# Moving the wait for the experts phase's last output stores into the combine phase

A Trainium2 kernel in raw Bass, reviewed for correctness before it was run.

## The reference

~~~python
import math
import jax
import jax.numpy as jnp
from jax import lax
import numpy as np
D_MODEL = 1024
BATCH = 1
SEQ = 512
DEPTH = 1
HEAD_DIM = 64
NSA_HEADS = 8
NSA_KV_HEADS = 2
NSA_REP = NSA_HEADS // NSA_KV_HEADS
CMP_LEN = 32
CMP_STRIDE = 16
CMP_HID = 256
SEL_LEN = 64
SEL_TOPN = 16
WINDOW = 512
SEL_FORCE = 1e4
MLA_HEADS = 8
Q_LORA = 256
KV_LORA = 128
QK_NOPE = 64
QK_ROPE = 32
V_DIM = 64
ROPE_THETA = 10000.0
N_BUCKETS = 32
MAX_DISTANCE = 2048
PEER_HEADS = 8
PEER_NKEYS = 128
PEER_EXPERTS = PEER_NKEYS * PEER_NKEYS
PEER_QDIM = 256
PEER_TOPK = 16
PEER_CHUNK = 128
Q_BLOCK = 128
EPS = 1e-6
NEG = -1e30
NSA_WIDTH = NSA_HEADS * HEAD_DIM
MLA_WIDTH = MLA_HEADS * V_DIM
KV_WIDTH = NSA_KV_HEADS * HEAD_DIM
IN_SIZES = (NSA_WIDTH,) + (KV_WIDTH,) * 6 + (3 * NSA_HEADS, Q_LORA, KV_LORA, QK_ROPE)
IN_TOTAL = NSA_WIDTH + 6 * KV_WIDTH + 3 * NSA_HEADS + Q_LORA + KV_LORA + QK_ROPE
kernel_name = "hymba_nsa_mla_peer_block"
def rmsnorm(x, g):
    xf = x.astype(jnp.float32)
    y = xf * lax.rsqrt(jnp.mean(xf * xf, axis=-1, keepdims=True) + EPS)
    return (y * g.astype(jnp.float32)).astype(x.dtype)
def split_columns(z):
    out, start = [], 0
    for size in IN_SIZES:
        out.append(z[..., start:start + size])
        start += size
    return out
def t5_bucket(dist):
    dist = jnp.maximum(dist, 0)
    max_exact = N_BUCKETS // 2
    d = jnp.maximum(dist, 1).astype(jnp.float32)
    large = max_exact + (jnp.log(d / max_exact) / math.log(MAX_DISTANCE / max_exact)
                         * (N_BUCKETS - max_exact)).astype(jnp.int32)
    return jnp.where(dist < max_exact, dist, jnp.minimum(large, N_BUCKETS - 1))
def rope(x, positions):
    half = QK_ROPE // 2
    inv = ROPE_THETA ** (-jnp.arange(half, dtype=jnp.float32) / half)
    ang = positions.astype(jnp.float32)[..., None] * inv
    if x.ndim == 4:
        ang = ang[:, :, None, :]
    cos, sin = jnp.cos(ang), jnp.sin(ang)
    xf = x.astype(jnp.float32)
    x1, x2 = xf[..., :half], xf[..., half:]
    return jnp.concatenate([x1 * cos - x2 * sin, x1 * sin + x2 * cos], axis=-1).astype(x.dtype)
def nsa_mixer(q, kc, vc, ks, vs, kw, vw, gates, cmp_pos, cmp_k_w1, cmp_k_w2, cmp_v_w1, cmp_v_w2, t5_bias):
    B, S = q.shape[0], q.shape[1]
    G, R, dh = NSA_KV_HEADS, NSA_REP, HEAD_DIM
    n_cmp = (S - CMP_LEN) // CMP_STRIDE + 1
    n_sel = S // SEL_LEN
    n_top = min(SEL_TOPN, n_sel)
    n_qb = S // Q_BLOCK
    wk = WINDOW + Q_BLOCK
    scale = dh ** -0.5
    cmp_start = jnp.arange(n_cmp) * CMP_STRIDE
    cmp_end = cmp_start + CMP_LEN - 1
    cidx = cmp_start[:, None] + jnp.arange(CMP_LEN)[None, :]
    def compress(raw, w1, w2):
        blk = raw[:, cidx] + cmp_pos[None, None, :, None, :]
        blk = jnp.moveaxis(blk, 3, 2).reshape(B, n_cmp, G, CMP_LEN * dh)
        return jax.nn.gelu(blk @ w1, approximate=False) @ w2
    k_cmp = compress(kc, cmp_k_w1, cmp_k_w2)
    v_cmp = compress(vc, cmp_v_w1, cmp_v_w2)
    sel_start = jnp.arange(n_sel) * SEL_LEN
    overlap = ((cmp_start[:, None] < sel_start[None, :] + SEL_LEN)
               & (cmp_end[:, None] >= sel_start[None, :])).astype(jnp.float32)
    ks_blk = ks.reshape(B, n_sel, SEL_LEN, G, dh).transpose(0, 3, 1, 2, 4)
    vs_blk = vs.reshape(B, n_sel, SEL_LEN, G, dh).transpose(0, 3, 1, 2, 4)
    gather_blocks = jax.vmap(jax.vmap(lambda blocks, idx: blocks[idx]))
    kw_pad = jnp.pad(kw, ((0, 0), (WINDOW, 0), (0, 0), (0, 0)))
    vw_pad = jnp.pad(vw, ((0, 0), (WINDOW, 0), (0, 0), (0, 0)))
    w_dist = WINDOW + jnp.arange(Q_BLOCK)[:, None] - jnp.arange(wk)[None, :]
    w_rel_ok = (w_dist >= 0) & (w_dist < WINDOW)
    w_bias = jnp.moveaxis(t5_bias[t5_bucket(w_dist)], -1, 0).reshape(G, R, Q_BLOCK, wk).astype(jnp.float32)
    bias_tbl = t5_bias.reshape(N_BUCKETS, G, R).astype(jnp.float32)
    g_ix = jnp.arange(G)[None, :, None, None]
    q_b = q.reshape(B, n_qb, Q_BLOCK, G, R, dh).transpose(1, 0, 3, 4, 2, 5)
    g_b = gates.reshape(B, n_qb, Q_BLOCK, G, R, 3).transpose(1, 0, 3, 4, 2, 5)
    def block(args):
        i, qi, gi = args
        t = i * Q_BLOCK + jnp.arange(Q_BLOCK)
        dist_c = t[:, None] - cmp_end[None, :]
        ok_c = dist_c >= 0
        bias_c = jnp.moveaxis(t5_bias[t5_bucket(dist_c)], -1, 0).reshape(G, R, Q_BLOCK, n_cmp).astype(jnp.float32)
        s_c = jnp.einsum('bgrqd,bkgd->bgrqk', qi, k_cmp).astype(jnp.float32) * scale + bias_c
        p_c = jax.nn.softmax(jnp.where(ok_c, s_c, NEG), axis=-1) * jnp.any(ok_c, axis=-1)[:, None]
        o_c = jnp.einsum('bgrqk,bkgd->bgrqd', p_c.astype(qi.dtype), v_cmp)
        imp = jnp.einsum('bgrqk,ks->bgqs', p_c, overlap)
        cur = t // SEL_LEN
        sid = jnp.arange(n_sel)[None, :]
        forced = (sid == 0) | (sid == cur[:, None]) | (sid == cur[:, None] - 1)
        imp = jnp.where(sid <= cur[:, None], imp + jnp.where(forced, SEL_FORCE, 0.0), NEG)
        _, sel = lax.top_k(imp, n_top)
        k_g = gather_blocks(ks_blk, sel).reshape(B, G, Q_BLOCK, n_top * SEL_LEN, dh)
        v_g = gather_blocks(vs_blk, sel).reshape(B, G, Q_BLOCK, n_top * SEL_LEN, dh)
        pos_g = (sel[..., None] * SEL_LEN + jnp.arange(SEL_LEN)).reshape(B, G, Q_BLOCK, n_top * SEL_LEN)
        dist_s = t[:, None] - pos_g
        bias_s = jnp.moveaxis(bias_tbl[t5_bucket(dist_s), g_ix], -1, 2)
        s_s = jnp.einsum('bgrqd,bgqkd->bgrqk', qi, k_g).astype(jnp.float32) * scale + bias_s
        p_s = jax.nn.softmax(jnp.where((dist_s >= 0)[:, :, None], s_s, NEG), axis=-1)
        o_s = jnp.einsum('bgrqk,bgqkd->bgrqd', p_s.astype(qi.dtype), v_g)
        k_w = lax.dynamic_slice_in_dim(kw_pad, i * Q_BLOCK, wk, axis=1)
        v_w = lax.dynamic_slice_in_dim(vw_pad, i * Q_BLOCK, wk, axis=1)
        ok_w = w_rel_ok & ((i * Q_BLOCK - WINDOW + jnp.arange(wk)) >= 0)[None, :]
        s_w = jnp.einsum('bgrqd,bkgd->bgrqk', qi, k_w).astype(jnp.float32) * scale + w_bias
        p_w = jax.nn.softmax(jnp.where(ok_w, s_w, NEG), axis=-1)
        o_w = jnp.einsum('bgrqk,bkgd->bgrqd', p_w.astype(qi.dtype), v_w)
        return gi[..., 0:1] * o_c + gi[..., 1:2] * o_s + gi[..., 2:3] * o_w
    out = lax.map(block, (jnp.arange(n_qb), q_b, g_b))
    return out.transpose(1, 0, 4, 2, 3, 5).reshape(B, S, NSA_WIDTH)
def mla_mixer(c_q, c_kv, k_rope_raw, positions, q_norm_g, w_q_up, kv_norm_g, w_kv_up):
    B, S = c_q.shape[0], c_q.shape[1]
    H = MLA_HEADS
    qh = (rmsnorm(c_q, q_norm_g) @ w_q_up).reshape(B, S, H, QK_NOPE + QK_ROPE)
    q_nope, q_rope = qh[..., :QK_NOPE], rope(qh[..., QK_NOPE:], positions)
    kv = (rmsnorm(c_kv, kv_norm_g) @ w_kv_up).reshape(B, S, H, QK_NOPE + V_DIM)
    k_nope, v = kv[..., :QK_NOPE], kv[..., QK_NOPE:]
    k_rope = rope(k_rope_raw, positions)
    scale = (QK_NOPE + QK_ROPE) ** -0.5
    n_qb = S // Q_BLOCK
    qn_b = q_nope.reshape(B, n_qb, Q_BLOCK, H, QK_NOPE).transpose(1, 0, 2, 3, 4)
    qr_b = q_rope.reshape(B, n_qb, Q_BLOCK, H, QK_ROPE).transpose(1, 0, 2, 3, 4)
    kpos = jnp.arange(S)
    def block(args):
        i, qn, qr = args
        s = (jnp.einsum('bqhd,bkhd->bhqk', qn, k_nope)
             + jnp.einsum('bqhd,bkd->bhqk', qr, k_rope)).astype(jnp.float32) * scale
        t = i * Q_BLOCK + jnp.arange(Q_BLOCK)
        p = jax.nn.softmax(jnp.where(kpos[None, :] <= t[:, None], s, NEG), axis=-1)
        return jnp.einsum('bhqk,bkhd->bqhd', p.astype(v.dtype), v)
    out = lax.map(block, (jnp.arange(n_qb), qn_b, qr_b))
    return out.transpose(1, 0, 2, 3, 4).reshape(B, S, MLA_WIDTH)
def peer_ffn(h, w_q, keys1, keys2, u, v):
    B, S, D = h.shape
    K = PEER_TOPK
    q = (h @ w_q).reshape(B, S, PEER_HEADS, 2, PEER_QDIM // 2)
    s1 = jnp.einsum('bshd,nd->bshn', q[..., 0, :], keys1).astype(jnp.float32)
    s2 = jnp.einsum('bshd,nd->bshn', q[..., 1, :], keys2).astype(jnp.float32)
    v1, i1 = lax.top_k(s1, K)
    v2, i2 = lax.top_k(s2, K)
    cand = (v1[..., :, None] + v2[..., None, :]).reshape(B, S, PEER_HEADS, K * K)
    cid = (i1[..., :, None] * PEER_NKEYS + i2[..., None, :]).reshape(B, S, PEER_HEADS, K * K)
    top, pos = lax.top_k(cand, K)
    eid = jnp.take_along_axis(cid, pos, axis=-1)
    gate = jax.nn.softmax(top, axis=-1).astype(h.dtype)
    n_ch = (B * S) // PEER_CHUNK
    h_c = h.reshape(n_ch, PEER_CHUNK, D)
    e_c = eid.reshape(n_ch, PEER_CHUNK, PEER_HEADS * K)
    g_c = gate.reshape(n_ch, PEER_CHUNK, PEER_HEADS * K)
    def chunk(args):
        hx, e, g = args
        act = jax.nn.gelu(jnp.einsum('cd,ced->ce', hx, u[e]), approximate=False)
        return jnp.einsum('ce,ced->cd', g * act, v[e])
    return lax.map(chunk, (h_c, e_c, g_c)).reshape(B, S, D)
def setup_inputs(seed: int = 0) -> dict:
    key = jax.random.key(seed)
    k = jax.random.split(key, 26)
    L = DEPTH
    def nrm(kk, shape, scale):
        return jax.random.normal(kk, shape, jnp.float32) * scale
    def gain(kk, shape):
        return 1.0 + 0.05 * jax.random.normal(kk, shape, jnp.float32)
    positions = (jnp.arange(SEQ, dtype=jnp.int32)[None, :]
                 + jax.random.randint(k[1], (BATCH, 1), 0, 4096, dtype=jnp.int32))
    return {
        "x": nrm(k[0], (BATCH, SEQ, D_MODEL), 1.0),
        "positions": positions,
        "norm1_g": gain(k[2], (L, D_MODEL)),
        "w_in": nrm(k[3], (L, D_MODEL, IN_TOTAL), D_MODEL ** -0.5),
        "cmp_pos": nrm(k[4], (L, CMP_LEN, HEAD_DIM), 0.1),
        "cmp_k_w1": nrm(k[5], (L, CMP_LEN * HEAD_DIM, CMP_HID), (CMP_LEN * HEAD_DIM) ** -0.5),
        "cmp_k_w2": nrm(k[6], (L, CMP_HID, HEAD_DIM), CMP_HID ** -0.5),
        "cmp_v_w1": nrm(k[7], (L, CMP_LEN * HEAD_DIM, CMP_HID), (CMP_LEN * HEAD_DIM) ** -0.5),
        "cmp_v_w2": nrm(k[8], (L, CMP_HID, HEAD_DIM), CMP_HID ** -0.5),
        "t5_bias": nrm(k[9], (N_BUCKETS, NSA_HEADS), 0.5),
        "q_norm_g": gain(k[10], (L, Q_LORA)),
        "w_q_up": nrm(k[11], (L, Q_LORA, MLA_HEADS * (QK_NOPE + QK_ROPE)), Q_LORA ** -0.5),
        "kv_norm_g": gain(k[12], (L, KV_LORA)),
        "w_kv_up": nrm(k[13], (L, KV_LORA, MLA_HEADS * (QK_NOPE + V_DIM)), KV_LORA ** -0.5),
        "grp_norm_nsa": gain(k[14], (L, NSA_WIDTH)),
        "grp_norm_mla": gain(k[15], (L, MLA_WIDTH)),
        "w_out": nrm(k[16], (L, NSA_WIDTH + MLA_WIDTH, D_MODEL), (NSA_WIDTH + MLA_WIDTH) ** -0.5),
        "norm2_g": gain(k[17], (L, D_MODEL)),
        "peer_wq": nrm(k[18], (L, D_MODEL, PEER_HEADS * PEER_QDIM), D_MODEL ** -0.5),
        "peer_keys1": nrm(k[19], (L, PEER_NKEYS, PEER_QDIM // 2), (PEER_QDIM // 2) ** -0.5),
        "peer_keys2": nrm(k[20], (L, PEER_NKEYS, PEER_QDIM // 2), (PEER_QDIM // 2) ** -0.5),
        "peer_u": nrm(k[21], (L, PEER_EXPERTS, D_MODEL), D_MODEL ** -0.5),
        "peer_v": nrm(k[22], (L, PEER_EXPERTS, D_MODEL), PEER_HEADS ** -0.5),
        "final_g": gain(k[23], (D_MODEL,)),
    }
def reference(x, positions, norm1_g, w_in, cmp_pos, cmp_k_w1, cmp_k_w2, cmp_v_w1, cmp_v_w2, t5_bias,
              q_norm_g, w_q_up, kv_norm_g, w_kv_up, grp_norm_nsa, grp_norm_mla, w_out, norm2_g,
              peer_wq, peer_keys1, peer_keys2, peer_u, peer_v, final_g):
    B, S, _ = x.shape
    for l in range(DEPTH):
        h = rmsnorm(x, norm1_g[l])
        cols = split_columns(h @ w_in[l])
        q, kc, vc, ks, vs, kw, vw = [c.reshape(B, S, -1, HEAD_DIM) for c in cols[:7]]
        gates = jax.nn.sigmoid(cols[7].astype(jnp.float32)).astype(x.dtype).reshape(B, S, NSA_HEADS, 3)
        c_q, c_kv, k_rope = cols[8], cols[9], cols[10]
        o_nsa = nsa_mixer(q, kc, vc, ks, vs, kw, vw, gates, cmp_pos[l], cmp_k_w1[l], cmp_k_w2[l],
                          cmp_v_w1[l], cmp_v_w2[l], t5_bias)
        o_mla = mla_mixer(c_q, c_kv, k_rope, positions, q_norm_g[l], w_q_up[l], kv_norm_g[l], w_kv_up[l])
        mixed = jnp.concatenate([rmsnorm(o_nsa, grp_norm_nsa[l]), rmsnorm(o_mla, grp_norm_mla[l])], axis=-1)
        x = x + mixed @ w_out[l]
        x = x + peer_ffn(rmsnorm(x, norm2_g[l]), peer_wq[l], peer_keys1[l], peer_keys2[l], peer_u[l], peer_v[l])
    return rmsnorm(x, final_g)
_drawn_inputs = setup_inputs
def setup_inputs(seed=0):
    import zlib
    import numpy as np
    out = dict(_drawn_inputs(seed))
    spreads = {}
    factors = {}
    for name, (base, spread) in spreads.items():
        noise = np.random.default_rng([zlib.crc32(name.encode()), seed]).standard_normal(out[name].shape)
        drawn = base * np.exp(spread * noise) if base else spread * noise
        out[name] = jnp.asarray(drawn.astype(out[name].dtype))
    for name, factor in factors.items():
        out[name] = (out[name] * factor).astype(out[name].dtype)
    return out
~~~

## The kernel before

This version passed the check below.

Parts that the change does not touch are left out, as marked.

~~~python
from contextlib import ExitStack
import numpy as np
import concourse.bass as bass
from concourse import mybir
F32 = mybir.dt.float32
F32R = mybir.dt.float32r
BF16 = mybir.dt.bfloat16
I32 = mybir.dt.int32
U32 = mybir.dt.uint32
ALU = mybir.AluOpType
ACT = mybir.ActivationFunctionType
X = mybir.AxisListType.X
P = 128
D = 1024
S = 512
QT = S // P
KD = D // P
DH = 64
HEADS = 8
GROUPS = 2
NSA_W = HEADS * DH
CMP_LEN, CMP_STRIDE, CMP_HID = 32, 16, 256
N_CMP = (S - CMP_LEN) // CMP_STRIDE + 1
LP = CMP_LEN * DH // P
HT = CMP_HID // P
Q_LORA, KV_LORA, NOPE, ROPE = 256, 128, 64, 32
HALF = ROPE // 2
QK = NOPE + ROPE
MLA_SCALE = QK ** -0.5
NSA_SCALE = DH ** -0.5
EPS = 1e-6
NEG = -1e30
BUCKETS = 32
R_CQ, R_CKV, R_VS, R_VW, R_KR, R_G = 0, 256, 384, 512, 640, 672
ROW_W = 696
C_KC, C_VC, C_KS, C_KW, C_Q = 0, 1, 2, 3, 4
N_COLS = 8
BIAS_L = 1024
BIAS_W = 896
NKEYS = 128
TOPK = 16
PH = 8
EXP_BUF = 2
TWO_PI_HI = 6.28125
TWO_PI_MID = float(np.float32(0.0019350051879882812))
TWO_PI_LO = float(2 * np.pi - 6.28125 - 0.0019350051879882812)
ROUND = 12582912.0
PI_IN = 3.1415925
# ... lines 49 to 59 left out
def project(nc, io, m, psum):
    with ExitStack() as ctx:
        sb = m.scratch().take
        def sem(name):
            return ctx.enter_context(nc.semaphore(name))
# ... lines 65 to 99 left out
        neg_ok, eye_ok, ones_ok = sem("neg_ok"), sem("eye_ok"), sem("ones_ok")
        block = ctx.enter_context(nc.Block())
        @block.sync
        def _(sp):
# ... lines 104 to 307 left out
def latents(nc, io, m, psum):
    with ExitStack() as ctx:
        sb = m.scratch().take
        def sem(name):
            return ctx.enter_context(nc.semaphore(name))
# ... lines 313 to 325 left out
        gate_e = sem("gate_e")
        block = ctx.enter_context(nc.Block())
        @block.scalar
        def _(act):
# ... lines 330 to 425 left out
def attend(nc, io, m, psum):
# ... lines 427 to 432 left out
    RING = 4
    outs = [(i, c) for pair in pairs for c in range(2) for i in pair]
    finish = [max(u for u, (ui, b, _) in enumerate(units) if ui == i and (b == 3) == (c == 1)) for i, c in outs]
    with ExitStack() as ctx:
        sb = m.scratch().take
        def sem(name):
            return ctx.enter_context(nc.semaphore(name))
# ... lines 440 to 454 left out
        seen_ok = sem("seen_ok")
        block = ctx.enter_context(nc.Block())
        S_BANK, T_BANK, O_BANK = 0, 3, 5
        S_N, T_N, O_N = 3, 2, 3
        FACTOR, TURN, VALUES, DRAIN = 1, 2, 4, 5
# ... lines 460 to 484 left out
        def _(sp):
            sp.dma_start(m.gain[:, 0, :], io.grp_gain).then_inc(m.gain_in, 16)
            sp.dma_start(m.gain[:, 1, :], io.g2).then_inc(m.gain_in, 16)
            for k in range(2):
                sp.dma_start(m.wo_raw[:, k, :], io.w_out[:, k, :]).then_inc(m.wo_in[k], 16)
        @block.tensor
        def _(pe):
# ... lines 492 to 658 left out
def output(nc, io, m, psum):
    with ExitStack() as ctx:
        sb = m.scratch().take
        def sem(name):
            return ctx.enter_context(nc.semaphore(name))
# ... lines 664 to 673 left out
        y_sq, y_var, y_std, y_rs, y_dg, yT_mm, hi_ok, lo_ok = (
            sem("y_sq"), sem("y_var"), sem("y_std"), sem("y_rs"), sem("y_dg"), sem("yT_mm"), sem("hi_ok"), sem("lo_ok"))
        block = ctx.enter_context(nc.Block())
        banks = [(t, b) for t in range(QT) for b in range(2)]
        @block.sync
        def _(sp):
            for k in range(2, KD):
                sp.wait_ge(wl_ok, k - 1)
                sp.dma_start(m.wo_raw[:, k % 2, :], io.w_out[:, k, :]).then_inc(m.wo_in[k % 2], 16)
            for t in range(QT):
                sp.wait_ge(y_ok, 2 * QT + 2 * t + 2)
# ... lines 685 to 792 left out
def peer_scores(nc, io, m, psum):
    with ExitStack() as ctx:
        sb = m.scratch().take
        def sem(name):
            return ctx.enter_context(nc.semaphore(name))
# ... lines 798 to 804 left out
        hi_ok, lo_ok, q_mm, q_ok, s_mm, s_ok = (
            sem("wqhi_ok"), sem("wqlo_ok"), sem("pq_mm"), sem("pq_ok"), sem("ps_mm"), sem("ps_ok"))
        block = ctx.enter_context(nc.Block())
        rounds = PH
        @block.sync
# ... lines 810 to 820 left out
            def split(h, c):
                act.wait_ge(raw_in[c], 16 * h + 16)
                act.activation(hi[:, c].rearrange("p k n -> p (k n)"), raw[:, c].rearrange("p k n -> p (k n)"),
                               ACT.Copy).then_inc(hi_ok, 1)
            split(0, 0)
            split(0, 1)
            def queries(h, c):
                act.wait_ge(q_mm, 2 * h + 1 + c)
                act.activation(qp[:, c, :], psum[:, c, :], ACT.Copy).then_inc(q_ok, 1)
            with act.Fori(1, rounds) as h:
                for c in range(2):
                    queries(h - 1, c)
                    split(h, c)
            for c in range(2):
                queries(rounds - 1, c)
        @block.vector
        def _(dve):
            def split(h, c):
                dve.wait_ge(hi_ok, 2 * h + 1 + c)
                dve.tensor_tensor(lo[:, c].rearrange("p k n -> p (k n)"), raw[:, c].rearrange("p k n -> p (k n)"),
                                  hi[:, c].rearrange("p k n -> p (k n)").bitcast(F32), ALU.subtract).then_inc(lo_ok, 1)
            def scores(h, c):
                dve.wait_ge(s_mm, 2 * h + 1 + c)
                for t in range(QT):
                    ins = dve.tensor_copy(m.ps[:, bass.ds(t * 2 * PH + 2 * h + c, 1), :].rearrange("p a n -> p (a n)"),
                                          psum[:, 2 + c, t * P:(t + 1) * P])
                ins.then_inc(s_ok, 1)
            split(0, 0)
            split(0, 1)
            with dve.Fori(1, rounds) as h:
                for c in range(2):
                    split(h, c)
                for c in range(2):
                    scores(h - 1, c)
            for c in range(2):
                scores(rounds - 1, c)
        @block.tensor
        def _(pe):
            def turn(h, first):
                for c in range(2):
                    pe.wait_ge(lo_ok, 2 * h + 1 + c)
                    if not first:
                        pe.wait_ge(q_ok, 2 * h - 1 + c)
                    product3(pe, psum[:, c, :], hi[:, c], lo[:, c], m.h_hi, m.h_lo).then_inc(q_mm, 1)
                for c in range(2):
                    pe.wait_ge(q_ok, 2 * h + 1 + c)
                    if not first:
                        pe.wait_ge(s_ok, 2 * h - 1 + c)
                    for t in range(QT):
                        mm = pe.matmul(psum[:, 2 + c, t * P:(t + 1) * P], qp[:, c, t * P:(t + 1) * P], keys[:, c, :],
                                       start=True, stop=True)
                    mm.then_inc(s_mm, 1)
            pe.wait_ge(keys_in, 16)
            turn(0, True)
            with pe.Fori(1, rounds) as h:
                turn(h, False)
N_TILES = NKEYS
ROUNDS = N_TILES // 2
R_ROUNDS = QT * PH
TOK = S // (ROUNDS - R_ROUNDS)
QUAD = 4
CHUNK = P
C_ROUNDS = CHUNK // TOK
STORED = S - CHUNK
def experts(nc, io, m, psum):
    with ExitStack() as ctx:
        sb = m.scratch().take
        def sem(name):
            return ctx.enter_context(nc.semaphore(name))
        raw = sb("u_raw", [P, 2, KD, P])
        hi = sb("u_hi", [P, 2, KD, P], F32R)
        lo = sb("u_lo", [P, 2, KD, P], F32R)
        act_out = sb("act_out", [P, 2, S])
        routed = m.routed
        raw_in = [sem("u_in0"), sem("u_in1")]
        hi_ok, lo_ok, a_mm, a_ok = sem("uhi_ok"), sem("ulo_ok"), sem("a_mm"), sem("a_ok")
        a_out = [sem("a_out0"), sem("a_out1")]
        r_step, routed_ok, g_exp, g_norm, slot_mm, slot_ok = (
            sem("r_step"), sem("routed_ok"), sem("g_exp"), sem("g_norm"), sem("slot_mm"), sem("slot_ok"))
        hot_ok, is1_ok, w_mm, w_ok, w_out = sem("hot_ok"), sem("is1_ok"), sem("w_mm"), sem("w_ok"), [sem("w_out0"), sem("w_out1")]
        iota_ok, w_ahead = sem("iota_ok"), sem("w_ahead")
        block = ctx.enter_context(nc.Block())
        def load(sp, r, c):
            sp.wait_ge(lo_ok, 2 * r - 1 + c)
            sp.dma_start(raw[:, c], io.uT[bass.ds(2 * r + c, 1)].rearrange("o p k n -> p (o k) n")
                         ).then_inc(raw_in[c], 16)
        def store(sp, r, c):
            sp.wait_ge(a_ok, 2 * r + 1 + c)
            sp.dma_start(io.acts[bass.ds(2 * r + c, 1)].rearrange("o p n -> p (o n)"), act_out[:, c, :]
                         ).then_inc(a_out[c], 16)
        @block.sync
        def _(sp):
            for c in range(2):
                sp.dma_start(raw[:, c], io.uT[c]).then_inc(raw_in[c], 16)
            def turn(r, last=False):
                if not last:
                    for c in range(2):
                        load(sp, r + 1, c)
                for c in range(2):
                    store(sp, r, c)
            slice_keys = NKEYS // C_ROUNDS
            def store_gates(ch, k, signal):
                cols = slice(ch * CHUNK, (ch + 1) * CHUNK)
                sp.dma_start(io.gates[bass.ds(k, slice_keys), :, cols].rearrange("a b t -> b a t"),
                             m.dense[:, ch % 2, bass.ds(k, slice_keys), :]).then_inc(signal, 16)
            with sp.Fori(0, R_ROUNDS) as r:
                turn(r)
            for ch in range(QT):
                first = R_ROUNDS + ch * C_ROUNDS
                start = first
                if ch:
                    sp.wait_ge(w_ok, ch * CHUNK // QUAD)
                if ch == QT - 1:
                    for k in range(2):
                        turn(first + k)
                        store_gates(ch - 1, k * slice_keys, w_ahead)
                    turn(first + 2)
                    store_gates(ch - 1, 2 * slice_keys, w_out[(ch - 1) % 2])
                    sp.wait_ge(w_ahead, 32)
                    for c in range(2):
                        sp.dma_start(m.v_raw[:, c, :], io.v[c]).then_inc(m.v_in[c], 16)
                    start = first + 3
                with sp.Fori(start, first + C_ROUNDS - (ch == QT - 1)) as r:
                    turn(r)
                    if ch:
                        store_gates(ch - 1, (r - first) * slice_keys, w_out[(ch - 1) % 2])
            turn(ROUNDS - 1, last=True)
            store_gates(QT - 2, NKEYS - slice_keys, w_out[(QT - 2) % 2])
            sp.wait_ge(w_ok, QT * CHUNK // QUAD)
            sp.wait_ge(w_out[0], 16 * (2 * C_ROUNDS - 2))
            for c in range(2):
                sp.wait_ge(a_out[c], 16 * ROUNDS)
        @block.gpsimd
        def _(pool):
            pool.iota(m.iota[:, :], pattern=[[1, P]], base=0, channel_multiplier=0,
                      allow_small_or_imprecise_dtypes=True).then_inc(iota_ok, 1)
            pool.iota(m.iota4[:, :, :], pattern=[[1, P], [0, QUAD]], base=0, channel_multiplier=0,
                      allow_small_or_imprecise_dtypes=True).then_inc(iota_ok, 1)
            pool.wait_ge(w_ahead, 32)
            pool.wait_ge(w_out[1], 16 * C_ROUNDS)
            for c in range(2):
                pool.wait_ge(a_out[c], 16)
                pool.dma_start(m.acts_in[:, c, :], io.acts[c]).then_inc(m.ag_in[c], 16)
                pool.dma_start(m.gates_in[:, c, :], io.gates[c, :, 0:STORED]).then_inc(m.ag_in[c], 16)
        @block.scalar
        def _(act):
            def split(r, c):
                act.wait_ge(raw_in[c], 16 * r + 16)
                act.activation(hi[:, c].rearrange("p k n -> p (k n)"), raw[:, c].rearrange("p k n -> p (k n)"),
                               ACT.Copy).then_inc(hi_ok, 1)
            def gelu(r, c, first=False):
                act.wait_ge(a_mm, 2 * r + 1 + c)
                if not first:
                    act.wait_ge(a_out[c], 16 * r)
                act.activation(act_out[:, c, :], psum[:, c, :], ACT.Gelu).then_inc(a_ok, 1)
            split(0, 0)
            split(0, 1)
            for c in range(2):
                gelu(0, c, True)
                split(1, c)
            with act.Fori(1, R_ROUNDS) as r:
                for c in range(2):
                    gelu(r, c)
                    split(r + 1, c)
            act.wait_ge(routed_ok, R_ROUNDS)
            act.activation(routed[:, 2], routed[:, 2], ACT.Exp).then_inc(g_exp, 1)
            def turn(r, r0, ch, last=False, between=False):
                if between:
                    for c in range(2):
                        gelu(r, c)
                        split(r + 1, c)
                for c in range(2):
                    if not between:
                        gelu(r, c)
                        if not last:
                            split(r + 1, c)
                    for b in range(2):
                        n = 2 * c + b
                        q = (r - R_ROUNDS) * (TOK // QUAD) + n
                        act.wait_ge(w_mm, q + 1)
                        off = (r - r0) * TOK + n * QUAD
                        act.activation(m.dense[:, ch % 2, :, bass.ds(off, QUAD)].rearrange("p a t -> p t a"),
                                       psum[:, 2 + n % 2, :].rearrange("p (t a) -> p t a", t=QUAD),
                                       ACT.Copy).then_inc(w_ok, 1)
            for ch in range(QT):
                r0 = R_ROUNDS + ch * C_ROUNDS
                if ch >= 2:
                    act.wait_ge(w_out[ch % 2], 16 * C_ROUNDS)
                if ch == 0:
                    turn(r0, r0, ch, between=True)
                with act.Fori(r0 + (ch == 0), r0 + C_ROUNDS - (ch == QT - 1)) as r:
                    turn(r, r0, ch)
                if ch == QT - 1:
                    turn(ROUNDS - 1, r0, ch, last=True)
        @block.vector
        def _(dve):
            def split(r, c):
                dve.wait_ge(hi_ok, 2 * r + 1 + c)
                dve.tensor_tensor(lo[:, c].rearrange("p k n -> p (k n)"), raw[:, c].rearrange("p k n -> p (k n)"),
                                  hi[:, c].rearrange("p k n -> p (k n)").bitcast(F32), ALU.subtract).then_inc(lo_ok, 1)
            STEPS = 14
            low = -3.0e38
            def route(r):
                n = [0]
                def link(ins, before_max=False):
                    n[0] += 1
                    ins.then_inc(r_step, 1)
                    dve.wait_ge(r_step, r * STEPS + n[0])
# ... lines 1029 to 1098 left out
            def hots(r, n, first=False):
                q = (r - R_ROUNDS) * (TOK // QUAD) + n
                if not first:
                    dve.wait_ge(w_mm, q - 1)
                def row(x):
                    return x[:, bass.ds(q * QUAD, QUAD)].unsqueeze(1).to_broadcast([P, NKEYS, QUAD])
                dve.tensor_tensor(m.is1[:, n % 2], m.iota4[:, :, :], row(m.slot_key[:, 0]), ALU.is_equal
                                  ).then_inc(is1_ok, 1)
                dve.tensor_tensor(m.hot2[:, n % 2], m.iota4[:, :, :], row(m.slot_key[:, 1]), ALU.is_equal)
                dve.wait_ge(is1_ok, q + 1)
                for g in range(3):
                    ins = dve.tensor_tensor(m.hot1[:, n % 2, g], m.is1[:, n % 2], row(m.slot_gate[:, g]), ALU.mult)
                ins.then_inc(hot_ok, 1)
            def turn(r, first=False, last=False):
                for n in range(TOK // QUAD):
                    if not last and n == 2:
                        split(r + 1, 0)
# ... lines 1116 to 1118 left out
            turn(R_ROUNDS, first=True)
            with dve.Fori(R_ROUNDS + 1, ROUNDS - 1) as r:
                turn(r)
            turn(ROUNDS - 1, last=True)
        @block.tensor
        def _(pe):
            def tile(r, c, first=False):
                pe.wait_ge(lo_ok, 2 * r + 1 + c)
                if not first:
                    pe.wait_ge(a_ok, 2 * r - 1 + c)
                product3(pe, psum[:, c, :], hi[:, c], lo[:, c], m.h_hi, m.h_lo).then_inc(a_mm, 1)
            def gates(r, n, first):
                q = (r - R_ROUNDS) * (TOK // QUAD) + n
                if not (first and n < 2):
                    pe.wait_ge(w_ok, q - 1)
                pe.wait_ge(hot_ok, q + 1)
                for j in range(QUAD):
                    for g in range(3):
                        mm = pe.matmul(psum[:, 2 + n % 2, j * P:(j + 1) * P], m.hot2[:, n % 2, :, j],
                                       m.hot1[:, n % 2, g, :, j], start=(g == 0), stop=(g == 2))
                mm.then_inc(w_mm, 1)
            tile(0, 0, True)
            tile(0, 1, True)
            with pe.Fori(1, R_ROUNDS) as r:
                for c in range(2):
                    tile(r, c)
            def turn(r):
                for c in range(2):
                    tile(r, c)
                    gates(r, 2 * c, False)
                    gates(r, 2 * c + 1, False)
            tile(R_ROUNDS, 0)
            pe.wait_ge(g_norm, 3)
            for n in range(3):
                for t in range(QT):
                    mm = pe.transpose(psum[:, 4 + n, t * P:(t + 1) * P], routed[:, n, t * P:(t + 1) * P], m.eye[:, :])
                mm.then_inc(slot_mm, 1)
            tile(R_ROUNDS, 1)
            for n in range(TOK // QUAD):
                gates(R_ROUNDS, n, n < 2)
            with pe.Fori(R_ROUNDS + 1, ROUNDS) as r:
                turn(r)
def combine(nc, io, m, psum):
    with ExitStack() as ctx:
        sb = m.scratch().take
        def sem(name):
            return ctx.enter_context(nc.semaphore(name))
        raw, x2, fg = m.v_raw, sb("x2_back", [P, QT, D]), sb("final_gain", [P, D])
        hi = sb("v_hi", [P, 2, D], F32R)
        lo = sb("v_lo", [P, 2, D], F32R)
        acts, gates = m.acts_in, m.gates_in
        wa = sb("wa", [P, 2, S])
        wa_hi = sb("wa_hi", [P, 2, S], F32R)
        wa_lo = sb("wa_lo", [P, 2, S], F32R)
        early = m.early()
        junk = early.take("fjunk", [P, D])
        stat = early.take("fstat", [P, 4, QT])
        v_in, x2_in = m.v_in, sem("x2_in")
        ag_in = m.ag_in
        vhi_ok, vlo_ok, wa_ok, wahi_ok, walo_ok, o_mm = (
            sem("vhi_ok"), sem("vlo_ok"), sem("wa_ok"), sem("wahi_ok"), sem("walo_ok"), sem("o2_mm"))
        f_add, f_sq, f_var, f_std, f_rs, f_sc, f_ok, f_out = (
            sem("f_add"), sem("f_sq"), sem("f_var"), sem("f_std"), sem("f_rs"), sem("f_sc"), sem("f_ok"), sem("f_out"))
        block = ctx.enter_context(nc.Block())
        @block.sync
        def _(sp):
            def load(r, c):
                sp.dma_start(raw[:, c, :], io.v[bass.ds(2 * r + c, 1)].rearrange("o p n -> p (o n)")
                             ).then_inc(v_in[c], 16)
            with sp.Fori(1, ROUNDS) as r:
                for c in range(2):
                    sp.wait_ge(vlo_ok, 2 * r - 1 + c)
                    load(r, c)
            sp.dma_start(x2[:, :, :], io.x2.rearrange("(t p) d -> p t d", p=P)).then_inc(x2_in, 16)
            sp.dma_start(fg[:, :], io.final_g.partition_broadcast(P)).then_inc(x2_in, 16)
            for t in range(QT):
                sp.wait_ge(f_ok, t + 1)
                sp.dma_start(io.out.rearrange("(t p) d -> t p d", p=P)[t], x2[:, t, :]).then_inc(f_out, 16)
            sp.wait_ge(f_out, 16 * QT)
        @block.gpsimd
        def _(pool):
            with pool.Fori(1, ROUNDS) as r:
                for c in range(2):
                    pool.wait_ge(wa_ok, 2 * r - 1 + c)
                    pool.dma_start(acts[:, c, :], io.acts[bass.ds(2 * r + c, 1)].rearrange("o p n -> p (o n)")
                                   ).then_inc(ag_in[c], 16)
                    pool.dma_start(gates[:, c, :],
                                   io.gates[bass.ds(2 * r + c, 1), :, 0:STORED].rearrange("o p n -> p (o n)")
                                   ).then_inc(ag_in[c], 16)
        @block.scalar
        def _(act):
            def split(r, c, first=False):
                act.wait_ge(v_in[c], 16 * r + 16)
                if not first:
                    act.wait_ge(o_mm, 2 * r - 1 + c)
                act.activation(hi[:, c, :], raw[:, c, :], ACT.Copy).then_inc(vhi_ok, 1)
                act.wait_ge(wa_ok, 2 * r + 1 + c)
                act.activation(wa_hi[:, c, :], wa[:, c, :], ACT.Copy).then_inc(wahi_ok, 1)
            split(0, 0, True)
            split(0, 1, True)
            with act.Fori(1, ROUNDS) as r:
                for c in range(2):
                    split(r, c)
            for t in range(QT):
                act.wait_ge(f_add, t + 1)
                if t:
                    act.wait_ge(f_sq, t)
                act.activation(junk[:, :], x2[:, t, :], ACT.Square, accum_out=stat[:, 0, t:t + 1]).then_inc(f_sq, 1)
                act.wait_ge(f_var, t + 1)
                act.activation(stat[:, 2, t:t + 1], stat[:, 1, t:t + 1], ACT.Sqrt).then_inc(f_std, 1)
        @block.vector
        def _(dve):
            def split(r, c, first=False):
                dve.wait_ge(ag_in[c], 32 * r + 32)
                if not first:
                    dve.wait_ge(walo_ok, 2 * r - 1 + c)
                    dve.wait_ge(wahi_ok, 2 * r - 1 + c)
                dve.tensor_tensor(wa[:, c, 0:STORED], acts[:, c, 0:STORED], gates[:, c, :], ALU.mult)
                dve.tensor_tensor(wa[:, c, STORED:S], acts[:, c, STORED:S],
                                  m.dense[:, (QT - 1) % 2, bass.ds(2 * r + c, 1), :].rearrange("p o t -> p (o t)"),
                                  ALU.mult).then_inc(wa_ok, 1)
                dve.wait_ge(vhi_ok, 2 * r + 1 + c)
                dve.tensor_tensor(lo[:, c, :], raw[:, c, :], hi[:, c, :].bitcast(F32), ALU.subtract).then_inc(vlo_ok, 1)
                dve.wait_ge(wahi_ok, 2 * r + 1 + c)
                dve.tensor_tensor(wa_lo[:, c, :], wa[:, c, :], wa_hi[:, c, :].bitcast(F32), ALU.subtract
                                  ).then_inc(walo_ok, 1)
            split(0, 0, True)
            split(0, 1, True)
            with dve.Fori(1, ROUNDS) as r:
                for c in range(2):
                    split(r, c)
            dve.wait_ge(x2_in, 32)
            dve.wait_ge(o_mm, N_TILES)
            for t in range(QT):
                xt = x2[:, t, :].rearrange("p (b n) -> p b n", b=2)
                dve.tensor_tensor(xt, psum[:, 2 * t:2 * t + 2, :], xt, ALU.add).then_inc(f_add, 1)
            for t in range(QT):
                dve.wait_ge(f_sq, t + 1)
                dve.tensor_scalar(stat[:, 1, t:t + 1], stat[:, 0, t:t + 1], 1.0 / D, EPS, ALU.mult, ALU.add
                                  ).then_inc(f_var, 1)
                dve.wait_ge(f_std, t + 1)
                dve.reciprocal(stat[:, 3, t:t + 1], stat[:, 2, t:t + 1]).then_inc(f_rs, 1)
                dve.wait_ge(f_rs, t + 1)
                dve.scalar_tensor_tensor(out=x2[:, t, :], in0=x2[:, t, :], scalar=stat[:, 3, t:t + 1], in1=fg[:, :],
                                         op0=ALU.mult, op1=ALU.mult).then_inc(f_ok, 1)
        @block.tensor
        def _(pe):
            def tile(r, c, first=False, last=False):
                pe.wait_ge(vlo_ok, 2 * r + 1 + c)
                pe.wait_ge(walo_ok, 2 * r + 1 + c)
                for t in range(QT):
                    ts = slice(t * P, (t + 1) * P)
                    for b in range(2):
                        bs = slice(b * S, (b + 1) * S)
                        for n, (w, v) in enumerate(((wa_hi, hi), (wa_hi, lo), (wa_lo, hi))):
                            mm = pe.matmul(psum[:, 2 * t + b, :], w[:, c, ts], v[:, c, bs],
                                           start=(first and n == 0), stop=(last and n == 2), skip_group_check=True)
                mm.then_inc(o_mm, 1)
            tile(0, 0, first=True)
            tile(0, 1)
            with pe.Fori(1, ROUNDS - 1) as r:
                for c in range(2):
                    tile(r, c)
            tile(ROUNDS - 1, 0)
            tile(ROUNDS - 1, 1, last=True)
def hymba_peer_layer(nc, io, until=6):
    KB = 1024
# ... lines 1286 to 1309 left out
    m.lsum = kept.take("lsum", [P, QT])
    m.inv = kept.take("inv", [P, HALF])
    m.pos = kept.take("pos", [P, QT], I32)
    values_at = kept.at
    m.mla_values = lambda: Region(nc, values_at, values_at + 8 * KB)
    m.vm = kept.take("vm", [P, QT, HEADS * DH])
    attend_free = kept.at
    m.wq_up = kept.take("wq_up", [P, 2, HEADS * QK])
    m.wkv_up = kept.take("wkv_up", [P, HEADS * (NOPE + DH)])
    m.latT = kept.take("latT", [P, 3, S])
    tail = end // 32 * 32 - 29 * KB
    last = Region(nc, tail, end)
    m.o_lo = last.take("o_lo", [P, KD, S], F32R)
    m.ssq = last.take("ssq", [P, 2, S])
    m.wo_raw = last.take("wo_raw", [P, 2, D])
    m.gain = last.take("gain", [P, 2, KD])
    with ExitStack() as own:
        psum = own.enter_context(nc.psum_tensor("psum", [P, 8, S], F32))
        m.gain_in = own.enter_context(nc.semaphore("gain_in"))
        m.wo_in = [own.enter_context(nc.semaphore("wo_in0")), own.enter_context(nc.semaphore("wo_in1"))]
        m.scratch = lambda: Region(nc, kept.at, end)
        project(nc, io, m, psum)
        if until < 2:
            return m
        early = m.early()
        m.qmT = early.take("qmT", [QK, HEADS, S])
        m.kmT = early.take("kmT", [QK, HEADS, S])
        latents(nc, io, m, psum)
        m.scratch = lambda: Region(nc, attend_free, tail)
        m.o_hi = m.late().take("o_hi", [P, KD, S], F32R)
        attend(nc, io, m, psum)
        if until < 3:
            return m
        parts = m.early()
        m.h_hi = parts.take("h_hi", [P, KD, S], F32R)
        m.h_lo = parts.take("h_lo", [P, KD, S], F32R)
        m.scratch = lambda: Region(nc, rest, tail)
        output(nc, io, m, psum)
        if until < 4:
            return m
        m.dense = Region(nc, late, end).take("dense", [P, 2, NKEYS, CHUNK])
        after = late + 2 * NKEYS * CHUNK * 4
        before = Region(nc, late, after)
        m.ps = before.take("peer_s", [P, QT * PH * 2, NKEYS])
        m.cur = before.take("cur", [P, 2, NKEYS])
        m.cur2 = before.take("cur2", [P, 2, NKEYS])
        m.best = before.take("best", [P, 2, TOPK])
        m.where = before.take("where", [P, 2, TOPK], U32)
        m.wheref = before.take("wheref", [P, 2, TOPK])
        m.cand = before.take("cand", [P, TOPK * TOPK])
        m.cand2 = before.take("cand2", [P, TOPK * TOPK])
        m.ctop = before.take("ctop", [P, TOPK])
        m.cpos = before.take("cpos", [P, TOPK], U32)
        m.rc = before.take("rc", [P, 2, TOPK], U32)
        m.rcf = before.take("rcf", [P, 2, TOPK])
        m.pause = before.take("pause", [P, 1])
        m.pick = before.take("pick", [P, 2, TOPK, TOPK])
        m.gsum = before.take("gsum", [P, 2, QT * PH])
        m.scratch = lambda: Region(nc, after, end)
        peer_scores(nc, io, m, psum)
        if until < 5:
            return m
        slots = Region(nc, after, end)
        m.slot_key = slots.take("slot_key", [P, 2, S], BF16)
        m.slot_gate = slots.take("slot_gate", [P, 3, S], BF16)
        m.iota4 = slots.take("iota4", [P, NKEYS, QUAD], BF16)
        turned = Region(nc, slots.at, end)
        m.routed = turned.take("routed", [P, 3, S])
        m.slot_rest = turned.take("slot_rest", [P, S])
        m.is1 = slots.take("is1", [P, 2, NKEYS, QUAD], BF16)
        m.hot2 = slots.take("hot2", [P, 2, NKEYS, QUAD], BF16)
        m.hot1 = slots.take("hot1", [P, 2, 3, NKEYS, QUAD], BF16)
        ahead = Region(nc, late, after)
        m.v_raw = ahead.take("v_raw", [P, 2, D])
        m.acts_in = ahead.take("acts_in", [P, 2, S])
        m.gates_in = ahead.take("gates_in", [P, 2, STORED])
        m.ag_in = [own.enter_context(nc.semaphore("ag_in0")), own.enter_context(nc.semaphore("ag_in1"))]
        m.v_in = [own.enter_context(nc.semaphore("v_in0")), own.enter_context(nc.semaphore("v_in1"))]
        m.scratch = lambda: Region(nc, slots.at, end)
        experts(nc, io, m, psum)
        if until < 6:
            return m
        m.scratch = lambda: Region(nc, ahead.at, late + NKEYS * CHUNK * 4)
        combine(nc, io, m, psum)
    return m
def bucket_onehot():
    dist = S - 1 - np.arange(BIAS_L)
    d = np.maximum(dist, 1).astype(np.float32)
    exact = BUCKETS // 2
    large = exact + (np.log(d / exact) / np.float32(np.log(2048 / exact)) * (BUCKETS - exact)).astype(np.int32)
    bucket = np.where(dist < exact, np.maximum(dist, 0), np.minimum(large, BUCKETS - 1))
    bucket = np.where(dist < 0, BUCKETS, bucket)
    return (np.arange(BUCKETS + 1)[:, None] == bucket[None, :]).astype(np.float32)
def layout(inputs):
    c = np.ascontiguousarray
    a = {k: np.asarray(v) for k, v in inputs.items()}
    def tiles(w):
        return c(w.reshape(-1, P, w.shape[1]).transpose(1, 0, 2))
    def column_tiles(w):
        return c(w.reshape(-1, P, w.shape[1] // P, P).transpose(2, 1, 0, 3))
    sizes = [NSA_W] + [GROUPS * DH] * 6 + [3 * HEADS, Q_LORA, KV_LORA, ROPE]
    cuts = np.split(a["w_in"][0], np.cumsum(sizes)[:-1], axis=1)
    q, kc, vc, ks, vs, kw, vw, gates, cq, ckv, kr = cuts
    q = q.reshape(D, GROUPS, HEADS // GROUPS, DH).transpose(0, 2, 1, 3).reshape(D, NSA_W)
    kv_up = a["w_kv_up"][0].reshape(KV_LORA, HEADS, 2, NOPE).transpose(0, 2, 1, 3).reshape(KV_LORA, -1)
    pairs = a["cmp_pos"][0].reshape(LP, P).T
    return {
        "x": c(a["x"].reshape(S, D)),
        "positions": c(a["positions"].reshape(QT, P).T),
        "g1": c(a["norm1_g"][0].reshape(KD, P).T),
        "qkvg": c(np.concatenate([a["q_norm_g"][0], a["kv_norm_g"][0]]).reshape(3, P).T),
        "cmp_posT": c(pairs),
        "w_rows": tiles(np.concatenate([cq, ckv, vs, vw, kr, gates], axis=1)),
        "w_cols": column_tiles(np.concatenate([kc, vc, ks, kw, q], axis=1)),
        "w1k": tiles(a["cmp_k_w1"][0]),
        "w1v": tiles(a["cmp_v_w1"][0]),
        "w2": c(np.stack([tiles(a["cmp_k_w2"][0]), tiles(a["cmp_v_w2"][0])], axis=1)),
        "t5": c(a["t5_bias"]),
        "bucket_onehot": bucket_onehot(),
        "inv_freq": (10000.0 ** (-np.arange(HALF, dtype=np.float32) / HALF)).astype(np.float32),
        "wq_up": tiles(a["w_q_up"][0]),
        "wkv_up": c(kv_up),
        "grp_gain": c(np.concatenate([a["grp_norm_nsa"][0], a["grp_norm_mla"][0]]).reshape(KD, P).T),
        "w_out": tiles(a["w_out"][0]),
        "g2": c(a["norm2_g"][0].reshape(KD, P).T),
        "wq": column_tiles(a["peer_wq"][0]),
        "keysT": c(np.stack([a["peer_keys1"][0].T, a["peer_keys2"][0].T], axis=1)),
        "uT": c(a["peer_u"][0].reshape(NKEYS, P, KD, P).transpose(0, 3, 2, 1)),
        "v": c(a["peer_v"][0].reshape(NKEYS, P, D)),
        "final_g": c(a["final_g"]),
    }
class Dram:
    def __init__(self, nc, arrays):
        def given(name):
            a = arrays[name]
            return nc.dram_tensor(name, a.shape, mybir.dt.from_np(a.dtype), kind="ExternalInput").ap()
        def scratch(name, shape):
            return nc.dram_tensor(name, shape, F32, kind="Internal").ap()
        self.x = given("x")
        self.positions = given("positions")
        self.g1 = given("g1")
        self.qkvg = given("qkvg")
        self.cmp_posT = given("cmp_posT")
        self.w_rows = given("w_rows")
        self.w_cols = given("w_cols")
        self.w1k = given("w1k")
        self.w1v = given("w1v")
        self.w2 = given("w2")
        self.t5 = given("t5")
        self.bucket_onehot = given("bucket_onehot")
        self.inv_freq = given("inv_freq")
        self.wq_up = given("wq_up")
        self.wkv_up = given("wkv_up")
        self.grp_gain = given("grp_gain")
        self.w_out = given("w_out")
        self.g2 = given("g2")
        self.wq = given("wq")
# ... lines 1467 to 1475 left out
        self.out = nc.dram_tensor("out", (S, D), F32, kind="ExternalOutput").ap()
# ... lines 1477 to 1485 left out
~~~

## The change

The experts phase used to end with the sync engine waiting until every store of activations and gates to DRAM had landed, so the next phase could not start before then. The change keeps the store semaphores `a_out` and `w_out` alive across both phases. It moves the waits to the Pool queue in `combine`, ahead of the loop that reads those DRAM arrays back. Round 0 already has its data prefetched, so its splits and matmuls can overlap the tail of the stores.

~~~diff
--- before.py
+++ after.py
@@ -893,12 +893,12 @@
         act_out = sb("act_out", [P, 2, S])
         routed = m.routed
         raw_in = [sem("u_in0"), sem("u_in1")]
         hi_ok, lo_ok, a_mm, a_ok = sem("uhi_ok"), sem("ulo_ok"), sem("a_mm"), sem("a_ok")
-        a_out = [sem("a_out0"), sem("a_out1")]
+        a_out, w_out = m.a_out, m.w_out
         r_step, routed_ok, g_exp, g_norm, slot_mm, slot_ok = (
             sem("r_step"), sem("routed_ok"), sem("g_exp"), sem("g_norm"), sem("slot_mm"), sem("slot_ok"))
-        hot_ok, is1_ok, w_mm, w_ok, w_out = sem("hot_ok"), sem("is1_ok"), sem("w_mm"), sem("w_ok"), [sem("w_out0"), sem("w_out1")]
+        hot_ok, is1_ok, w_mm, w_ok = sem("hot_ok"), sem("is1_ok"), sem("w_mm"), sem("w_ok")
         iota_ok, w_ahead = sem("iota_ok"), sem("w_ahead")
         block = ctx.enter_context(nc.Block())
         def load(sp, r, c):
             sp.wait_ge(lo_ok, 2 * r - 1 + c)
@@ -945,12 +945,8 @@
                     if ch:
                         store_gates(ch - 1, (r - first) * slice_keys, w_out[(ch - 1) % 2])
             turn(ROUNDS - 1, last=True)
             store_gates(QT - 2, NKEYS - slice_keys, w_out[(QT - 2) % 2])
-            sp.wait_ge(w_ok, QT * CHUNK // QUAD)
-            sp.wait_ge(w_out[0], 16 * (2 * C_ROUNDS - 2))
-            for c in range(2):
-                sp.wait_ge(a_out[c], 16 * ROUNDS)
         @block.gpsimd
         def _(pool):
             pool.iota(m.iota[:, :], pattern=[[1, P]], base=0, channel_multiplier=0,
                       allow_small_or_imprecise_dtypes=True).then_inc(iota_ok, 1)
@@ -1196,8 +1192,11 @@
                 sp.dma_start(io.out.rearrange("(t p) d -> t p d", p=P)[t], x2[:, t, :]).then_inc(f_out, 16)
             sp.wait_ge(f_out, 16 * QT)
         @block.gpsimd
         def _(pool):
+            for c in range(2):
+                pool.wait_ge(m.a_out[c], 16 * ROUNDS)
+            pool.wait_ge(m.w_out[0], 16 * (2 * C_ROUNDS - 2))
             with pool.Fori(1, ROUNDS) as r:
                 for c in range(2):
                     pool.wait_ge(wa_ok, 2 * r - 1 + c)
                     pool.dma_start(acts[:, c, :], io.acts[bass.ds(2 * r + c, 1)].rearrange("o p n -> p (o n)")
@@ -1382,8 +1381,10 @@
         ahead = Region(nc, late, after)
         m.v_raw = ahead.take("v_raw", [P, 2, D])
         m.acts_in = ahead.take("acts_in", [P, 2, S])
         m.gates_in = ahead.take("gates_in", [P, 2, STORED])
+        m.a_out = [own.enter_context(nc.semaphore("a_out0")), own.enter_context(nc.semaphore("a_out1"))]
+        m.w_out = [own.enter_context(nc.semaphore("w_out0")), own.enter_context(nc.semaphore("w_out1"))]
         m.ag_in = [own.enter_context(nc.semaphore("ag_in0")), own.enter_context(nc.semaphore("ag_in1"))]
         m.v_in = [own.enter_context(nc.semaphore("v_in0")), own.enter_context(nc.semaphore("v_in1"))]
         m.scratch = lambda: Region(nc, slots.at, end)
         experts(nc, io, m, psum)
~~~

## The check

The check is the build for the chip, then a run in the instruction-level simulator with its race detector on. The run must end, and the outputs must be finite and agree with the reference within bounds. The ways it can end:

A. it passes
B. a data race: two accesses to the same memory (SBUF, PSUM or DRAM) that nothing orders, a PSUM bank conflict among them
C. a semaphore race: a wait that different increments can meet, or an increment or clear that is not ordered with a wait and can change what the wait sees
D. deadlock or hang: instructions wait on each other for ever, whether the build finds the cycle, the simulator stops, or the run times out
E. NaN or inf turns up in an output or on the way
F. wrong values: finite, but they differ from the reference by more than the check allows
G. a read of memory that was never written or still holds another tile's data, or an access out of bounds
H. the build refuses the kernel: no space, an operand or instruction that the hardware rules do not allow, or a check of the builder such as low-precision accumulation
I. the chip stops the program with an error

## The review, before the run

**Semaphore lifetime.** `a_out` and `w_out` now come from `own`, opened before `experts`, so late DMA increments cannot hit a recycled semaphore. Nothing else increments them.

**Counts.** `a_out[c]` gets one store per round, 64 × 16 = 1024, which matches `16 * ROUNDS`. With TOK = 16, C_ROUNDS = 8 and `slice_keys` = 16, `w_out[0]` gets 8 stores from chunk 0. Chunk 2 adds 6 more, because its first two go to `w_ahead`. That is 14 × 16 = 224 = `16 * (2 * C_ROUNDS - 2)`. Every wait can be met, and the stores do not depend on `combine`, so there is no cycle.

**DRAM read-back.** Rounds 1 to 63 of `io.acts` and `io.gates` are loaded by Pool after its new waits. Chunk 1 was already covered by the `w_out[1]` wait in `experts`. Round 0 is prefetched under the old conditions. This side is safe.

**The removed `w_ok` wait.** ACT's last copies into dense half 1 are read by DVE in round 0. They now rest on the engine join at the end of the block. `peer_scores` ends in the same way, with its last two `s_ok` increments unwaited. This is acceptable if the join drains the engines. It does not cover the sync engine's DMAs: `attend` starts the `wo_raw` loads there and hands their semaphores on, so such transfers may cross a block end.

**SBUF reuse, the weak place.** The old `sp.wait_ge(w_out[0], ...)` protected more than DRAM. The chunk 2 stores read `m.dense[:, 0]`, and `combine` takes its scratch from that same half: `Region(nc, ahead.at, late + NKEYS * CHUNK * 4)`.

One slice of 16 keys is 16 × 128 × 4 = 8 KB per partition, so store k reads late + 8k to 8k + 8 KB. The prefetch buffers take 8 + 4 + 3 = 15 KB, inside slices 0 and 1, which `w_ahead` guards. The scratch follows:
- `x2_back` 15–31 KB and `final_gain` 31–35 KB
- `v_hi` 35–43 KB, in slices 4 and 5
- `v_lo` 43–51 KB, in slices 5 and 6
- `wa` 51–55 KB, in slice 6
- `wa_hi` 55–59 KB, in slices 6 and 7
- `wa_lo` 59–63 KB, in slice 7

Slices 2 to 7 signal `w_out[0]`. The only earlier wait on it is ACT's 128 at ch == 2, which covers chunk 0. The last store, `store_gates(QT - 2, NKEYS - slice_keys, ...)`, is SP's final instruction in `experts`. It moves 1 MiB, several microseconds by the Trainium skill's DMA page (DMA: Bandwidth & Descriptors).

Round 0 of `combine` then proceeds as follows:
- ACT waits for `v_in[c]` ≥ 16, met by the prefetch, and writes `hi[:, c, :]`.
- DVE waits for `ag_in[c]` ≥ 32, also met by the prefetch, and writes `wa`, `lo` and `wa_lo`.
- ACT waits for `wa_ok` and writes `wa_hi`.

None of these waits follows from `w_out[0]` ≥ 224. Pool's new wait blocks only Pool, and so only the loads from r = 1 on. Both `split(0, 0, True)` and `split(0, 1, True)` can overwrite dense bytes that a store is still reading. That is an unordered write after a DMA read, on ACT and DVE alike. If it strikes, wrong gates for chunk 2 land in DRAM.

`x2_back` and `final_gain` load only after the round loop, which depends on Pool's loads, so they are ordered. The acts stores read `act_out`, allocated from `slots.at` beyond the dense area, and `combine`'s scratch does not touch it.

**Other checks.** Shapes, dtypes, PSUM use and arithmetic are unchanged. ACT and DVE waiting for `m.w_out[0]` before their first scratch writes, or the SP wait kept, would order these accesses.

The place that deserves the least trust is round 0's scratch writes against the slice 2–7 gate stores.

Chances: A 8%, B 85%, C 3%, D 1%, E 0.5%, F 1.5%, G 0.5%, H 0.3%, I 0.2%.

Forecast: B

## The result

The version read memory that it had not written, or went out of bounds.

~~~text
RuntimeError: Attempt to read data for sbuf tensor dense_4169 (id: 82) accessed memory that's potentially conflicting with
  - wa_hi_6019 (line 56, 
~~~

## The repair

A later version passed the same check. Against the failing version:

~~~diff
--- before.py
+++ after.py
@@ -1153,26 +1153,28 @@
             for n in range(TOK // QUAD):
                 gates(R_ROUNDS, n, n < 2)
             with pe.Fori(R_ROUNDS + 1, ROUNDS) as r:
                 turn(r)
 def combine(nc, io, m, psum):
     with ExitStack() as ctx:
         sb = m.scratch().take
         def sem(name):
             return ctx.enter_context(nc.semaphore(name))
-        raw, x2, fg = m.v_raw, sb("x2_back", [P, QT, D]), sb("final_gain", [P, D])
+        raw = m.v_raw
         hi = sb("v_hi", [P, 2, D], F32R)
         lo = sb("v_lo", [P, 2, D], F32R)
         acts, gates = m.acts_in, m.gates_in
         wa = sb("wa", [P, 2, S])
         wa_hi = sb("wa_hi", [P, 2, S], F32R)
         wa_lo = sb("wa_lo", [P, 2, S], F32R)
         early = m.early()
+        x2 = early.take("x2_back", [P, QT, D])
+        fg = early.take("final_gain", [P, D])
         junk = early.take("fjunk", [P, D])
         stat = early.take("fstat", [P, 4, QT])
         v_in, x2_in = m.v_in, sem("x2_in")
         ag_in = m.ag_in
         vhi_ok, vlo_ok, wa_ok, wahi_ok, walo_ok, o_mm = (
             sem("vhi_ok"), sem("vlo_ok"), sem("wa_ok"), sem("wahi_ok"), sem("walo_ok"), sem("o2_mm"))
         f_add, f_sq, f_var, f_std, f_rs, f_sc, f_ok, f_out = (
             sem("f_add"), sem("f_sq"), sem("f_var"), sem("f_std"), sem("f_rs"), sem("f_sc"), sem("f_ok"), sem("f_out"))
         block = ctx.enter_context(nc.Block())
@@ -1384,19 +1386,19 @@
         m.gates_in = ahead.take("gates_in", [P, 2, STORED])
         m.a_out = [own.enter_context(nc.semaphore("a_out0")), own.enter_context(nc.semaphore("a_out1"))]
         m.w_out = [own.enter_context(nc.semaphore("w_out0")), own.enter_context(nc.semaphore("w_out1"))]
         m.ag_in = [own.enter_context(nc.semaphore("ag_in0")), own.enter_context(nc.semaphore("ag_in1"))]
         m.v_in = [own.enter_context(nc.semaphore("v_in0")), own.enter_context(nc.semaphore("v_in1"))]
         m.scratch = lambda: Region(nc, slots.at, end)
         experts(nc, io, m, psum)
         if until < 6:
             return m
-        m.scratch = lambda: Region(nc, ahead.at, late + NKEYS * CHUNK * 4)
+        m.scratch = lambda: Region(nc, after, end)
         combine(nc, io, m, psum)
     return m
 def bucket_onehot():
     dist = S - 1 - np.arange(BIAS_L)
     d = np.maximum(dist, 1).astype(np.float32)
     exact = BUCKETS // 2
     large = exact + (np.log(d / exact) / np.float32(np.log(2048 / exact)) * (BUCKETS - exact)).astype(np.int32)
     bucket = np.where(dist < exact, np.maximum(dist, 0), np.minimum(large, BUCKETS - 1))
     bucket = np.where(dist < 0, BUCKETS, bucket)
~~~

## Which parts matter

Each of these was run through the same check:

- only the part of the repair at lines 1170 to 1170 (from `junk = early.take("fjunk", [P, D])`) of the failing version: read memory that it had not written, or went out of bounds, as before
- only the part of the repair at lines 1393 to 1393 (from `m.scratch = lambda: Region(nc, ahead.at, late + NKEYS * CHUNK * 4)`) of the failing version: was refused by the build ("AssertionError: SBUF tensor wa_lo_6020 at offset=226432 size=4096 overflows SBUF (230528 > 229376) /   line 1483, in kernel: hymba_peer_layer(nc, Dram(nc, arrays)) /   line 1394, in hymba_peer_layer: combine(nc, io, m, psum)")
- the repair without its part at lines 1162 to 1162 (from `raw, x2, fg = m.v_raw, sb("x2_back", [P, QT, D]), sb("final_gain", [P,`) of the failing version: was refused by the build ("AssertionError: SBUF tensor wa_lo_6020 at offset=226432 size=4096 overflows SBUF (230528 > 229376) /   line 1485, in kernel: hymba_peer_layer(nc, Dram(nc, arrays)) /   line 1396, in hymba_peer_layer: combine(nc, io, m, psum)")
- the repair without its part at lines 1393 to 1393 (from `m.scratch = lambda: Region(nc, ahead.at, late + NKEYS * CHUNK * 4)`) of the failing version: passed the check

## Why

**The fault.** The change deletes `sp.wait_ge(w_out[0], 16 * (2 * C_ROUNDS - 2))` from the end of `experts`. It puts the same wait on Pool in `combine`, ahead of the read-back loop. That protects DRAM, but the old line also protected SBUF.

The chunk 2 gate stores read `m.dense[:, 0]`. `combine` takes its scratch from that half, through `Region(nc, ahead.at, late + NKEYS * CHUNK * 4)`.

**The arithmetic.** A slice of 16 keys is 16 × 128 × 4 bytes, 8 KB per partition. Counted from `late`, slice 6 is 48–56 KB and slice 7 is 56–64 KB. The prefetch buffers take 15 KB. Then come `x2_back` to 31, `final_gain` to 35, `v_hi` to 43, `v_lo` to 51, `wa` to 55, `wa_hi` to 59 and `wa_lo` to 63. So `wa_hi` lies over the end of slice 6 and the start of slice 7.

**The order of events.**
1. SP issues `store_gates(QT - 2, NKEYS - slice_keys, ...)`, slice 7, as its last instruction in `experts`.
2. The block ends with the transfer outstanding.
3. In `combine`, `split(0, 0, True)` and `split(0, 1, True)` wait only on `v_in`, `ag_in` and each other's counters, with inputs already prefetched.
4. ACT writes `wa_hi` while Pool alone stands at the moved wait.
5. A later read of `dense` meets bytes that now belong to `wa_hi`, and the simulator refuses it.

The DVE read of dense in `combine` takes half 1, above 64 KB, so it cannot meet `wa_hi`. That leaves the stores of half 0.

**How far the exposure reaches.** ACT's `gelu` for round 63 waits for `a_out[c]` at 16 × 63, so the round 62 activation stores have completed. SP queued those behind slices 0 to 5. Slice 6 follows them, and slice 7 follows the round 63 stores. Only these two have nothing queued behind them that an engine waits for before `combine` writes.

**The repair.** The deciding lines take `x2_back` and `final_gain` out of the scratch and into `early`. That frees 20 KB, so the scratch ends at 43 KB, below slice 6. The repair without its line 1393 has exactly this layout, and it passed. It still overlaps slices 2 to 5, and the queue order above is a possible reason that this was tolerated.

Adding the `early.take` lines alone failed as before. The names were bound to `early`, but the old line 1162 still took both tensors' 20 KB from the scratch, so `v_hi` and the tensors after it did not move. The two parts belong together.

Line 1393 moves the scratch to `Region(nc, after, end)`. The check does not need it, but it removes every overlap of the scratch with dense. It could not be used alone: the build found `wa_lo` ending at 230528, above 229376. With the two tensors gone the scratch is 28 KB. It stays clear of `act_out`, which by the `take` sizes lies 40–44 KB past `after` and is still being read by the last activation stores.

The full repair is therefore a cure: the bytes being read are no longer written. It also keeps the overlap that the change was made for. Holding ACT and DVE at `m.w_out[0]` before their first scratch writes would also order the accesses (not run).

**Not settled.** The message is cut, so it does not name the slice. A read of slice 6 would also meet `wa`, which is written before `wa_hi`. The one entry shown therefore fits slice 7 better, but it does not prove it. Nor is it shown whether the simulator passed the partial repair by queue order or by timing alone.

## On a chip

Yes, depending on timing: a late store would send bytes of `wa_hi` or its neighbours to `io.gates` as chunk 2 gates, and `combine` would read them back as wrong weights with no error. This rests on the code and on the Trainium skill's DMA page (DMA: Bandwidth & Descriptors), by which only the full completion count tells that all of a transfer's data has landed. No chip run is shown.

## The review in hindsight

The review named the cause but chose B instead of G. The deciding step was laying the scratch over the 8 KB slices and seeing that "Pool's new wait blocks only Pool". It already called the hazard a write over "dense bytes that a store is still reading". If the write comes first, that read meets bytes owned by another tensor, which the simulator refuses on its own account. The review gave that outcome 0.5%.

One conclusion was too broad: "round 0's scratch writes against the slice 2–7 gate stores". The review was right that the only earlier wait on `w_out[0]` is ACT's 128, but it looked only for direct waits. `act.wait_ge(a_out[c], 16 * r)` in `gelu`, read with SP's issue order, puts slices 2 to 5 ahead of a store that has completed. The partial repair that keeps the scratch over those slices passed. By that order the exposure was slices 6 and 7.

## What to carry to other kernels

Before moving a semaphore wait to another engine, list every memory that it protected. A store's completion wait guards both the destination and the source bytes, and the engine that reads the destination is often not the one that reuses the source. When a region is taken again in the next phase, lay the new tensors over the old one by offset and find the last DMA that reads each part. Taking the scratch from bytes that no transfer or engine still reads or writes can keep the overlap without another wait.
